# A change to a kernel

A Trainium2 kernel in Tile for eight cores. Each change is traced through the code before it is run; then its result is given, and at the end why.

## The inputs

From the reference program:

~~~python
D_MODEL = 2048
BATCH = 1
SEQ = 256
DEPTH = 2
GRID_W = 64
CTX_LEN = 256
ROT_DIM = 64
ROPE_THETA = 10000.0
EPS = 1e-6
BLOCK_Q = 128
MLA_HEADS = 6
MLA_NOPE = 128
MLA_ROPE = ROT_DIM
MLA_V = 128
MLA_Q_RANK = 512
MLA_KV_RANK = 256
NA_HEADS = 5
NA_DIM = 128
WIN_H = 8
WIN_W = 16
DIFF_HEADS = 5
DIFF_QK = ROT_DIM
DIFF_V = 2 * DIFF_QK
MLA_W = MLA_HEADS * MLA_V
NA_W = NA_HEADS * NA_DIM
DIFF_W = DIFF_HEADS * DIFF_V
MIX = MLA_W + NA_W + DIFF_W
IN_SIZES = (MLA_Q_RANK, MLA_KV_RANK, MLA_ROPE,
            NA_W, NA_W, NA_W,
            DIFF_HEADS * 2 * DIFF_QK, DIFF_HEADS * 2 * DIFF_QK, DIFF_W,
            MIX)
IN_WIDTH = int(sum(IN_SIZES))
IN_SPLITS = tuple(int(s) for s in np.cumsum(IN_SIZES)[:-1])
kernel_name = 'hybrid_mla_natten_diff_dit'
_drawn_inputs = setup_float32
def setup_float32(seed: int = 0) -> dict:
    key = jax.random.key(0)
    ks = jax.random.split(key, 20)
    def nrm(k, shape, s):
        return jax.random.normal(k, shape, jnp.float32) * s
    L, D = DEPTH, D_MODEL
    return {
        'x': nrm(ks[0], (BATCH, SEQ, D), 1.0),
        'c': nrm(ks[1], (BATCH, D), 1.0),
        'ctx': nrm(ks[2], (BATCH, CTX_LEN, D), 1.0),
        'c_ctx': nrm(ks[3], (D,), 1.0),
        'w_ada': nrm(ks[4], (L, D, 3 * D), 0.5 * D ** -0.5),
        'b_ada': nrm(ks[5], (L, 3 * D), 0.01),
        'norm_pre': 1.0 + nrm(ks[6], (L, D), 0.02),
        'norm_post': 1.0 + nrm(ks[7], (L, D), 0.02),
        'w_in': nrm(ks[8], (L, D, IN_WIDTH), D ** -0.5),
        'mla_q_norm': 1.0 + nrm(ks[9], (L, MLA_Q_RANK), 0.02),
        'mla_kv_norm': 1.0 + nrm(ks[10], (L, MLA_KV_RANK), 0.02),
        'w_uq': nrm(ks[11], (L, MLA_Q_RANK, MLA_HEADS * (MLA_NOPE + MLA_ROPE)), MLA_Q_RANK ** -0.5),
        'w_ukv': nrm(ks[12], (L, MLA_KV_RANK, MLA_HEADS * (MLA_NOPE + MLA_V)), MLA_KV_RANK ** -0.5),
        'na_rpb': nrm(ks[13], (L, NA_HEADS, 2 * WIN_H - 1, 2 * WIN_W - 1), 0.1),
        'diff_lq1': nrm(ks[14], (L, DIFF_QK), 0.1),
        'diff_lk1': nrm(ks[15], (L, DIFF_QK), 0.1),
        'diff_lq2': nrm(ks[16], (L, DIFF_QK), 0.1),
        'diff_lk2': nrm(ks[17], (L, DIFF_QK), 0.1),
        'diff_subln': 1.0 + nrm(ks[18], (L, DIFF_V), 0.02),
        'w_out': nrm(ks[19], (L, MIX, D), MIX ** -0.5),
    }
def setup_float32(seed=0):
    import zlib
    import numpy as np
    out = dict(_drawn_inputs(seed))
    spreads = {}
    factors = {'norm_pre': 4.555,
     'norm_post': 6.424,
     'mla_q_norm': 8.0,
     'mla_kv_norm': 8.0,
     'na_rpb': 8.0,
     'diff_subln': 7.524}
    for name, (base, spread) in spreads.items():
        noise = np.random.default_rng([zlib.crc32(name.encode()), seed]).standard_normal(out[name].shape)
        drawn = base * np.exp(spread * noise) if base else spread * noise
        out[name] = __import__('jax').numpy.asarray(drawn.astype(out[name].dtype))
    for name, factor in factors.items():
        out[name] = (out[name] * factor).astype(out[name].dtype)
    return out
def setup_inputs():
    return {k: jnp.asarray(v).astype(jnp.bfloat16) for k, v in setup_float32(0).items()}
~~~

## The kernel

This version passes the check below. Parts that the changes do not touch are left out, as marked.

~~~python
import math
import numpy as np
import concourse.bass as bass
from concourse import mybir
F32 = mybir.dt.float32
F32R = mybir.dt.float32r
F16 = mybir.dt.float16
BF = mybir.dt.bfloat16
AF = mybir.ActivationFunctionType
ALU = mybir.AluOpType
AX = mybir.AxisListType
GROUP = [list(range(8))]
# ... lines 13 to 46 left out
def kernel(tc, ins, outs):
# ... lines 48 to 52 left out
    pid = nc.partition_id()
    spid = apid = gpid = pid
    from contextlib import ExitStack
    with ExitStack() as es:
        P = es.enter_context(tc.sbuf_pool(name="persist", bufs=1))
        T = es.enter_context(tc.sbuf_pool(name="tmp", bufs=1))
        psA = es.enter_context(tc.psum_pool(name="psA", bufs=3))
        psS = es.enter_context(tc.psum_pool(name="psS", bufs=2))
        psT = es.enter_context(tc.psum_pool(name="psT", bufs=1))
        psO = es.enter_context(tc.psum_pool(name="psO", bufs=1))
        psM = es.enter_context(tc.psum_pool(name="psM", bufs=1))
        def pt(shape, dt, name):
            return P.tile(shape, dt, name=name, tag=name)
        def tt(shape, dt, name, bufs=None, tag=None):
            return T.tile(shape, dt, name=name, tag=tag or name) if bufs is None else T.tile(shape, dt, name=name, tag=tag or name, bufs=bufs)
        def gather1(dst, src, pattern):
            with tc.collective(replica_groups=GROUP, shared_outs=[dst], sems=1) as cc:
                (recv,) = cc.sems
                inc = cc.remote_dma_broadcast_einops(dst, src, remote_sem=recv, repeat=pattern)
                cc.wait_inc(recv, inc, acquire=[dst])
        open_block = []
        class Block:
            def __init__(self, outs_, n):
                self.cm = tc.collective(replica_groups=GROUP, shared_outs=outs_, sems=n)
            def __enter__(self):
                self.cc = self.cm.__enter__()
                self.left = list(self.cc.sems)
                open_block.append(self)
            def __exit__(self, *a):
                open_block.pop()
                return self.cm.__exit__(*a)
        def gather(dst, src, pattern):
            if not open_block:
                gather1(dst, src, pattern)
                return
            b = open_block[-1]
            recv = b.left.pop(0)
            inc = b.cc.remote_dma_broadcast_einops(dst, src, remote_sem=recv, repeat=pattern)
            b.cc.wait_inc(recv, inc, acquire=[dst])
        ET = mybir.EngineType
        startup = tc.manual_schedule(engines={ET.PE, ET.Activation, ET.DVE, ET.Pool, ET.SP})
        startup.__enter__()
        con = pt([128, 896], BF, "con")
        identB, flipB = con[:, 0:128], con[:, 128:256]
# ... lines 97 to 99 left out
        vr2 = pt([14, 128], BF, "vr2")
        xf = [P.tile([128, 2, 2048], BF, name=f"xf{h}", tag=("wo1", "Wa1")[h]) for h in range(2)]
        xr = [tt([128, 2, 256], BF, f"xr{h}", tag=("psq1", "psq2")[h]) for h in range(2)]
        trig = pt([128, 512], F32, "trig")
        cosT, sinT = trig[:, 0:256], trig[:, 256:512]
        lv = tt([1, 4, 2, 64], BF, "lv", tag="q1")
        nc.scalar.dma_start(out=ct[:, 0, :], in_=ins["c"][0].rearrange("(p k) -> p k", p=128))
        nc.scalar.dma_start(out=ct[:, 1, :], in_=ins["c_ctx"].rearrange("(p k) -> p k", p=128))
        nc.scalar.dma_start(out=con[:, 0:384], in_=table[:, 0:384])
        nc.scalar.dma_start(out=vr[0:4, :], in_=ins["norm_pre"].rearrange("l (t p) -> (l t) p", p=128))
        nc.scalar.preload_act_table_set("natural_log_exp_and_others")
        nc.gpsimd.dma_start(out=vr[4:8, :], in_=ins["norm_post"].rearrange("l (t p) -> (l t) p", p=128))
        for t in range(2):
            nc.gpsimd.dma_start(
                out=vr[8 + t : 20 : 2, :],
                in_=ins["b_ada"].rearrange("l (a r t p) -> (l a) r t p", a=3, r=8, t=2)[:, bass.ds(pid, 1), t, :].rearrange("a o p -> (a o) p"),
            )
# ... lines 117 to 123 stand in the diff
            nc.gpsimd.dma_start(out=vr2[10:14, :], in_=ins["mla_kv_norm"].rearrange("l (t p) -> (l t) p", p=128))
            nc.gpsimd.dma_start(out=trig[:], in_=table2[:, :])
            for i, nm in enumerate(("diff_lq1", "diff_lk1", "diff_lq2", "diff_lk2")):
                nc.gpsimd.dma_start(out=lv[:, i, :, :], in_=ins[nm].rearrange("(o l) d -> o l d", o=1))
        isB = pid // 5
        headA = pid - isB * pid
        pairB = isB * pid - isB * 5
        rpd = nc.dram_tensor("rpd", [2, 465], BF, kind="Internal")
        hid = nc.s_assert_within(headA, 0, 4, skip_runtime_bounds_check_because="pid below 5, else 0")
        for l in range(2):
            nc.gpsimd.dma_start(out=rpd[l : l + 1, :], in_=ins["na_rpb"][l, bass.ds(hid, 1)].rearrange("h a b -> h (a b)"))
        bg = tt([128, 4, 256], BF, "bg", tag="stg0")
        brev = pt([128, 4, 256], BF, "brev")
        def bias_loads():
            nc.sync.dma_start(out=con[:, 384:896], in_=table[:, 384:896])
            for l in range(2):
                for qr in range(4):
                    src = bass.AP(tensor=rpd, offset=l * 465 + (7 - qr) * 31 - 48, ap=[[1, 64], [31, 4], [1, 64]])
                    p0 = (qr % 2) * 64
                    nc.sync.dma_start(out=bg[p0 : p0 + 64, l * 2 + qr // 2, :].rearrange("p (a b) -> p a b", a=4), in_=src)
        def bias_make():
            nc.gpsimd.tensor_tensor(out=bg[:], in0=bg[:], in1=mask01.unsqueeze(1).broadcast_to([128, 4, 256]), op=ALU.mult)
# ... lines 146 to 155 stand in the diff
        def wload(out, in_, depth=2):
            d = nc.sync.dma_start(out=out, in_=in_)
            if len(chain) >= depth:
                tc.add_manual_dep(d.ins, chain[-depth].ins.name, mybir.DependencyInfo(mybir.DependencyClass.Sync, mybir.DependencyReason.DATA), reason="few weight loads in flight")
            chain.append(d)
        def load_ada(l, a, tile):
            wload(
                out=tile[:, :, a * 256 : a * 256 + 256],
# ... lines 164 to 181 stand in the diff
                off = off + pairB * 256
            lo_, hi_ = min(a_, b_), max(a_ + 512, b_ + 512)
            wcopy(l, i_ * 128, nc.s_assert_within(off, lo_, min(hi_, 6592), skip_runtime_bounds_check_because="column offset of the core's own block"), 128)
        upb = (pt([128, 4, 384], BF, "uqb"), pt([128, 2, 512], BF, "ukvb"))
        def cast_up(l):
# ... lines 187 to 206 stand in the diff
        load_ada(0, 1, wa[0])
        load_ada(0, 0, wa[0])
        load_x(0)
# ... lines 210 to 237 stand in the diff
        cf = pt([128, 16, 2], F32, "cf")
        nc.vector.tensor_copy(cf[:].rearrange("p k j -> p j k"), ct[:])
        def sigmoid(out, src, tmp):
            nc.scalar.activation(tmp, src, AF.Exp, scale=-1.0)
            nc.vector.tensor_scalar(out=tmp, in0=tmp, scalar1=1e18, scalar2=None, op0=ALU.min)
            nc.scalar.activation(tmp, tmp, AF.Ln, bias=1.0)
            nc.scalar.activation(out, tmp, AF.Exp, scale=-1.0)
        sgc = pt([128, 16, 2], F32, "sgc")
        ctmp = pt([128, 16, 2], F32, "ctmp")
        sigmoid(sgc[:], cf[:], ctmp[:])
        nc.vector.tensor_tensor(out=sgc[:], in0=sgc[:], in1=cf[:], op=ALU.mult)
# ... lines 249 to 254 stand in the diff
        nc.vector.tensor_copy(pv[:], pv_ps[:])
        adares = {nm: pt([128, n, 2, 2], F32, f"ada{nm}") for nm, n in (("0a", 2), ("0g", 1), ("1a", 2), ("1g", 1))}
        adaraw = {nm: pt([128, n * 2, 4], F32, f"adaraw{nm}") for nm, n in (("0a", 2), ("0g", 1), ("1a", 2), ("1g", 1))}
        gn = [pt([128, 2, 2], F32, f"gn{l}") for l in range(2)]
        m1 = pt([128, 2, 2], F32, "m1")
        def ada(l, parts, w, nm):
            n = len(parts)
            pa = psM.tile([128, n * 2, 4], F32, name="pa", tag="m")
            for i, a in enumerate(parts):
# ... lines 264 to 271 left out
            nc.vector.tensor_tensor(out=rf, in0=raw[:, :, 0:2], in1=raw[:, :, 2:4], op=ALU.add)
            for i, a in enumerate(parts):
                for t in range(2):
                    col = 8 + l * 6 + a * 2 + t
                    nc.vector.tensor_scalar(out=res[:, i, t, :], in0=res[:, i, t, :], scalar1=pv[:, col : col + 1], scalar2=None, op0=ALU.add)
            return res
        def modcols(l, res, m):
            for t in range(2):
                nc.vector.tensor_scalar(out=m[:, t, :], in0=res[:, 0, t, :], scalar1=1.0, scalar2=pv[:, l * 2 + t : l * 2 + t + 1], op0=ALU.add, op1=ALU.mult)
        def gatecols(l, res, gi, g):
            for t in range(2):
# ... lines 283 to 320 stand in the diff
                if c % 2:
# ... lines 322 to 335 stand in the diff
            for i in range(4):
                nc.vector.tensor_scalar(out=ssd[:, i, :], in0=identB, scalar1=ssq[:, i : i + 1], scalar2=None, op0=ALU.mult)
            st0b = psM.tile([128, 512], F32, name="st0b", tag="m")
# ... lines 339 to 372 stand in the diff
        yT = [pt([128, 512], F16, f"yT{h}") for h in range(2)]
        def send_h(hf, xn, m, sh):
            ho = tt([128, 2, 256], F16, "ho", tag="dt")
            j = 1 - hf
            nc.scalar.activation(ho[:, 0, :], xn[:, 0, :], AF.Identity, scale=m[:, 0, j : j + 1], bias=sh[:, 0, j : j + 1])
            nc.vector.tensor_scalar(out=ho[:, 1, :], in0=xn[:, 1, :], scalar1=m[:, 1, j : j + 1], scalar2=sh[:, 1, j : j + 1], op0=ALU.mult, op1=ALU.add)
            gather(hT[hf][:], ho[:].rearrange("p t r -> p (t r)"), "R p f -> S p R f")
        kT = pt([128, 2, 512], F32R, "kT")
        kR = pt([128, 512], F32R, "kR")
        Vt = pt([128, 4, 256], F16, "Vt")
        qn = [pt([128, 2, 256], F32R, f"qn{h}") for h in range(2)]
        sg = [pt([128, 2, 256], F16, f"sg{h}") for h in range(2)]
        def projT(l, hf, c0):
            ps = psA.tile([128, 256], F32, name="pj", tag="pj")
            wt, d0 = wcols(l, c0)
            for k in range(16):
# ... lines 389 to 409 stand in the diff
            if src_sb is None:
                qs = tt([128, 256], F32R, "ropeq")
                nc.scalar.activation(qs[:], src_ps, AF.Copy, scale=scale)
            else:
                qs = src_sb
            rp = psO.tile([128, 256], F32, name="rp", tag="o")
            nc.tensor.matmul(rp[:], rotR[:], qs[:] if src_sb is None else qs, start=True, stop=True)
            t1 = tt([128, 256], F32, "ropet1")
            nc.gpsimd.tensor_tensor(out=t1[:], in0=(qs[:] if src_sb is None else qs).bitcast(F32), in1=cosT, op=ALU.mult)
            t2 = tt([128, 256], F32, "ropet2")
            nc.vector.tensor_tensor(out=t2[:], in0=rp[:], in1=sinT, op=ALU.mult)
            for (o, p0, p1) in outs_:
                nc.gpsimd.tensor_tensor(out=o, in0=t1[p0:p1], in1=t2[p0:p1], op=ALU.add)
        def plainq(src_ps, scale, outs_):
            for (o, p0, p1) in outs_:
                nc.scalar.activation(o, src_ps[p0:p1], AF.Copy, scale=scale)
        def silu_g(l, hf, j, c0):
            ps = projT(l, hf, c0)
            e = tt([128, 256], F32, "sge")
            s = tt([128, 256], F32, "sgs")
            sigmoid(s[:], ps[:], e[:])
            nc.vector.tensor_tensor(out=sg[hf][:, j, :], in0=ps[:], in1=s[:], op=ALU.mult)
# ... lines 432 to 440 left out
        def transP(pn, n, PT, qt):
            tp = psT.tile([128, 4, 128], F16, name="ptp", tag="t")
# ... lines 443 to 451 left out
        def attend1(hf, j, scores, nm, pre=None):
            n = 256 if hf == 0 else 512
            PT = tt([128, 4, 256], F16, "PT", bufs=2)
            for qt in range(2):
                S = psS.tile([128, 512], F32, name="S", tag="S")
# ... lines 457 to 465 left out
        def na_attend(l, hf, pre=None):
            def scores(S, n, qt):
                q = qn[hf][:, 0, qt * 128 : qt * 128 + 128]
                nc.tensor.matmul(S[:, 0:n], q, kT[:, 0, 0:n], start=True, stop=hf == 0)
                if hf == 1:
                    nc.tensor.matmul(S[:, 256:512], flipB, brev[:, l * 2 + qt, :], start=False, stop=True)
            attend1(hf, 0, scores, "n", pre)
        def mla_attend(hf, j, pre=None):
            def scores(S, n, qt):
                nc.tensor.matmul(S[:, 0:n], qn[hf][:, j, qt * 128 : qt * 128 + 128], kT[:, j, 0:n], start=True, stop=False)
                nc.tensor.matmul(S[:, 0:n], qm[hf][:, j, qt * 128 : qt * 128 + 128], kR[:, 0:n], start=False, stop=True)
            attend1(hf, j, scores, "m", pre)
        def diff_attend(l, hf, pre=None):
            n = 256 if hf == 0 else 512
            PT = tt([128, 4, 256], F16, "PT", bufs=2)
            for qt in range(2):
                pr = []
                for j in range(2):
                    S = psS.tile([128, 512], F32, name="S", tag="S")
# ... lines 485 to 519 left out
        def mla_kv(l, hf):
            ck = latnorm(l, lat[l, hf][:, 7, :], 10 + 2 * l, 2, "k")
            for j in range(2):
                ps = psA.tile([128, 256], F32, name="pj", tag="pj")
                for k in range(2):
                    nc.tensor.matmul(ps[:], ukv[l][:, k, j * 256 : j * 256 + 128], ck[:, k, :], start=k == 0, stop=k == 1)
                nc.scalar.copy(kT[:, j, sl(hf)], ps[:])
            for rt in range(2):
                ps = psA.tile([128, 256], F32, name="pj", tag="pj")
                for k in range(2):
                    nc.tensor.matmul(ps[:], ck[:, k, rt * 128 : rt * 128 + 128], ukv[l][:, k, :].rearrange("p (j t c) -> p j t c", j=2, t=2)[:, :, 1, :], start=k == 0, stop=k == 1)
                nc.scalar.copy(Vt[:, hf * 2 + rt, :], ps[:])
        msc = 192.0 ** -0.5
        def mla_q(l, hf):
            cq = latnorm(l, lat[l, hf][:, 5:7, :].rearrange("p a b -> p (a b)"), 2 + 4 * l, 4, "q")
            for j in range(3):
                ps = psA.tile([128, 256], F32, name="pj", tag="pj")
                for k in range(4):
                    nc.tensor.matmul(ps[:], uq[l][:, k, j * 128 : j * 128 + 128], cq[:, k, :], start=k == 0, stop=k == 3)
                if j < 2:
                    nc.scalar.activation(qn[hf][:, j, :], ps[:], AF.Copy, scale=msc)
                else:
                    halves = [(qm[hf][0:64, 0, :], 0, 64), (qm[hf][64:128, 1, :], 64, 128)]
                    (rope if hf == 1 else plainq)(ps, msc, halves) if hf == 0 else rope(ps[:], msc, halves)
# ... lines 544 to 546 left out
        def armA_v(l, hf):
            for rt in range(2):
                pv_ = psA.tile([128, 256], F32, name="pj", tag="pj")
                for k in range(16):
                    o_ = (k % 2) * 256 + rt * 128
# ... lines 552 to 565 stand in the diff
            nc.tensor.matmul(ps[:], dupR[:], kr[:], start=True, stop=True)
            if hf == 1:
# ... lines 568 to 574 stand in the diff
                ps = psA.tile([128, 256], F32, name="pj", tag="pj")
                for s in range(16):
                    nc.tensor.matmul(ps[:], wo[l][:, s, t * 128 : t * 128 + 128], yA[hf][:, s // 2, (s % 2) * 256 : (s % 2) * 256 + 256], start=s == 0, stop=s == 15)
                yo.append(ps)
            return yo
        wres = [pt([128, 2, 256], F32, f"wres{h}") for h in range(2)]
        stsend = [pt([1, 3, 256], F32, "stsend")] * 2
        stgs = [None, None]
        def post_sums(l, hf):
            yo = outproj(l, hf)
            j = 1 - hf
            nq = 3 if l == 0 else 1
            w, sts = wres[hf], stsend[hf]
            sq = [tt([128, 2, 256], F32R, f"psq{i}") for i in range(nq)]
            for t in range(2):
                nc.scalar.activation(sq[0][:, t, :], yo[t][:], AF.Square)
                nc.vector.tensor_scalar(out=w[:, t, :], in0=yo[t][:], scalar1=gn[l][:, t, j : j + 1], scalar2=None, op0=ALU.mult)
            if l == 0:
                nc.scalar.activation(sq[2][:], w[:], AF.Square)
                nc.vector.tensor_tensor(out=sq[1][:], in0=w[:], in1=xT[hf][:], op=ALU.mult)
            stp = psS.tile([128, 512], F32, name="S", tag="S")
            stp2 = psS.tile([128, 512], F32, name="S", tag="S") if l == 0 else None
            for i in range(nq):
                dst = (stp if i < 2 else stp2)[:, (i % 2) * 256 : (i % 2) * 256 + 256]
                rowstat(dst, sq[i])
                nc.vector.tensor_copy(sts[:, i, :], dst[0:1, :])
        def post_gather(l, hf):
# ... lines 602 to 614 stand in the diff
            rsq(ry[:], tot[:, 0:256], 1.0 / 2048)
            r2 = None
            if l == 0:
                q1 = tt([128, 256], F32, "q1")
                nc.vector.tensor_tensor(out=q1[:], in0=tot2[:, 0:256], in1=ry[:], op=ALU.mult)
                nc.vector.scalar_tensor_tensor(out=q1[:], in0=tot[:, 256:512], scalar=2.0, in1=q1[:], op0=ALU.mult, op1=ALU.add)
                nc.vector.tensor_tensor(out=q1[:], in0=q1[:], in1=ry[:], op=ALU.mult)
                nc.vector.tensor_tensor(out=q1[:], in0=q1[:], in1=s0[:, sl(hf)], op=ALU.add)
                r2 = tt([128, 256], F32, "r2")
                rsq(r2[:], q1[:], 1.0 / 2048)
            xn = tt([128, 2, 256], F32, "xnew", tag="xn")
            nc.vector.tensor_tensor(out=xn[:], in0=w[:], in1=ry[:].unsqueeze(1).broadcast_to([128, 2, 256]), op=ALU.mult)
            nc.vector.tensor_tensor(out=xT[hf][:], in0=xn[:], in1=xT[hf][:], op=ALU.add)
            return xT[hf], r2
        def ada_gate0():
            gatecols(0, ada(0, (2,), wa[0], "0g"), 0, gn[0])
# ... lines 631 to 645 stand in the diff
        with tc.If(pid < 5) as cmp:
# ... lines 647 to 654 stand in the diff
        with cmp.Else():
            armB_kv(0, 0)
            mla_q(0, 0)
            mla_attend(0, 0, lambda: silu_g(0, 0, 0, 768))
            mla_attend(0, 1, lambda: silu_g(0, 0, 1, 896))
# ... lines 660 to 676 stand in the diff
            mla_attend(1, 1, lambda: silu_g(0, 1, 1, 896))
# ... lines 678 to 717 stand in the diff
        xb = tt([128, 2, 256], BF, "xb", tag="dt")
        nc.vector.tensor_copy(xb[:], xn[:])
        fp = psT.tile([128, 2, 256], BF, name="fp", tag="t")
        for t in range(2):
            for rt in range(2):
# ... lines 723 to 730 stand in the diff
                in_=fin[:, :, rt * 256 : rt * 256 + 256],
            )
        rest.__exit__(None, None, None)
~~~

## The check

Each version is built for the chip and then run in the instruction-level simulator with its race detector on. The run must end, and the outputs must be finite and agree with the reference within bounds. A version can fail by a data race, a semaphore race, a deadlock, NaN or inf, wrong values, a read of memory that it has not written, or a refusal by the build. The simulator fills memory that was never written with NaN and refuses most reads of bytes that still belong to an earlier tile. Tile gives a tile its slot at its first write; tiles of one tag take their slots in the order in which the code first writes them, while other ready work may be reordered; a deadlock over slots is found when the kernel is built. The race detector takes semaphore waits and drains, with what follows from them, as order. Queue order serves between TensorE's matmuls and transposes, except in the row-tile case below; on another engine it does not order a compute instruction's write after an earlier compute instruction's read, whatever the distance. It also counts as data races, when nothing orders them, two engines on one PSUM bank and 32-partition quadrant, reads included; two matmuls from different row tiles of one tiling mode into one bank and quadrant; and two Pool instructions in which different Q7 cores both read or both write the same 16 partitions, the cores being counted from each operand's start partition. A wait on an engine's compute instruction covers its earlier compute instructions. Most reads of SBUF or PSUM bytes last written under another tensor's name are refused, padding included.

## Change 1, to the kernel above

~~~diff
--- before.py
+++ after.py
@@ -117,7 +117,8 @@
         for hf, nm in enumerate(("ctx", "x")):
             nc.gpsimd.dma_start(out=xr[hf][:], in_=ins[nm][0][:, bass.ds(pid * 256, 256)].rearrange("(t p) d -> p t d", p=128))
         def load_x(hf):
-            wload(out=xf[hf][:], in_=ins[("ctx", "x")[hf]][0].rearrange("(t p) d -> p t d", p=128))
+            for t in range(2):
+                wload(out=xf[hf][:, t, :], in_=ins[("ctx", "x")[hf]][0, t * 128 : t * 128 + 128, :])
         def late_loads():
             nc.gpsimd.dma_start(out=vr2[0:2, :], in_=ins["diff_subln"][:, :])
             nc.gpsimd.dma_start(out=vr2[2:10, :], in_=ins["mla_q_norm"].rearrange("l (t p) -> (l t) p", p=128))
@@ -146,10 +147,10 @@
             nc.gpsimd.tensor_tensor(out=brev[:], in0=bg[:], in1=maskadd.unsqueeze(1).broadcast_to([128, 4, 256]), op=ALU.add)
         wa = [pt([128, 16, 768], BF, "wa") for _ in range(1)]
         Wa = [pt([128, 16, 512], BF, "Wa0"), None]
-        Wb = [pt([128, 16, 576], BF, "Wb0"), None]
+        Wb = [pt([128, 16, 512], BF, "Wb0"), None]
         def wcols(l, c0, n=128):
             return (Wa[l], c0) if c0 < 512 else (Wb[l], c0 - 512)
-        wo = [pt([128, 16, 256], BF, "wo0"), None]
+        wo = [None, None]
         uq = [None, None]
         ukv = [None, None]
         chain = []
@@ -164,18 +165,15 @@
                 in_=ins["w_ada"][l, :, bass.ds(spid * 256 + a * 2048, 256)].rearrange("(p k) c -> p k c", p=128),
             )
         SLOT_A = (1472, 3392, 2112, 4032, 832, 2752, 5440, 6080)
-        SLOT_B = (0, 128, 2112, 4032, 832, 2752, 4672, 4800)
-        KR0 = 1024
+        SLOT_B = (0, 128, 768, 4032, 832, 2752, 4672, 4800)
+        KR0 = 256
         def wcopy(l, dst, off, n):
             t_, d_ = wcols(l, dst)
             wload(out=t_[:, :, d_ : d_ + n], in_=ins["w_in"][l, :, bass.ds(off, n)].rearrange("(k p) c -> p k c", p=128))
         def load_slot(l, i_):
             if l == 1 and Wb[1] is None:
-                Wb[1] = P.tile([128, 16, 576], BF, name="Wb1", tag="wa")
+                Wb[1] = P.tile([128, 16, 512], BF, name="Wb1", tag="wa")
                 Wa[1] = pt([128, 16, 512], BF, "Wa1")
-            if i_ == 8:
-                wcopy(l, KR0, 768, 64)
-                return
             a_, b_ = SLOT_A[i_], SLOT_B[i_]
             off = headA * 128 + isB * (b_ - a_) + a_
             if i_ in (0, 1, 6, 7):
@@ -187,20 +185,18 @@
             uq[l] = pt([128, 4, 384], F32R, "uq")
             ukv[l] = pt([128, 2, 512], F32R, "ukv")
             nc.gpsimd.tensor_copy(ukv[l][:], upb[1][:])
-            nc.gpsimd.tensor_copy(uq[l][:], upb[0][:])
+            heads = upb[0][:].rearrange("p k (j c) -> p k j c", j=2)
+            for (d, n, c) in ((0, 128, 0), (256, 64, 128)):
+                for j in range(2):
+                    nc.gpsimd.tensor_copy(uq[l][:, :, d + j * n : d + j * n + n], heads[:, :, j, c : c + n])
         def load_up(l):
             uqb, ukvb = upb
             gb = nc.s_assert_within(pairB, 0, 2, skip_runtime_bounds_check_because="0 below 5, then 0 to 2")
             nc.sync.dma_start(out=ukvb[:], in_=ins["w_ukv"][l, :, bass.ds(gb * 512, 512)].rearrange("(k p) c -> p k c", p=128))
-            for (dst, off, n) in ((0, 0, 128), (128, 192, 128), (256, 128, 64), (320, 320, 64)):
-                nc.sync.dma_start(
-                    out=uqb[:, :, dst : dst + n],
-                    in_=ins["w_uq"][l, :, bass.ds(gb * 384 + off, n)].rearrange("(k p) c -> p k c", p=128),
-                )
+            nc.sync.dma_start(out=uqb[:], in_=ins["w_uq"][l, :, bass.ds(gb * 384, 384)].rearrange("(k p) c -> p k c", p=128))
         def load_wout(l):
             w = ins["w_out"]
-            if l == 1:
-                wo[1] = pt([128, 16, 256], BF, "wo1")
+            wo[l] = pt([128, 16, 256], BF, f"wo{l}")
             wload(out=wo[l][:, 0:10:2, :], in_=w[l, 768:1408, :].rearrange("(r p) c -> p r c", p=128))
             wload(out=wo[l][:, 1:10:2, :], in_=w[l, 1408:2048, :].rearrange("(r p) c -> p r c", p=128))
             wload(out=wo[l][:, 10:16, :], in_=w[l, 0:768, :].rearrange("(r p) c -> p r c", p=128))
@@ -210,28 +206,23 @@
         load_slot(0, 0)
         load_slot(0, 1)
         load_x(1)
-        load_slot(0, 8)
-        load_slot(0, 2)
-        load_slot(0, 3)
+        for i_ in (2, 3):
+            load_slot(0, i_)
         load_up(0)
         load_ada(0, 2, wa[0])
         for i_ in (4, 5, 6, 7):
             load_slot(0, i_)
         bias_loads()
-        identH = pt([128, 128], F16, "identH")
-        nc.vector.tensor_copy(identH[:], identB)
-        rotR = pt([128, 128], F32R, "rotR")
-        nc.vector.tensor_copy(rotR[:], con[:, 256:384])
-        dupR = pt([64, 128], F32R, "dupR")
-        for i in range(2):
-            nc.vector.tensor_copy(dupR[:, i * 64 : i * 64 + 64], con[0:64, 0:64])
-        onesR = pt([128, 128], F32R, "onesR")
-        nc.vector.memset(onesR[:].bitcast(F32), 1.0)
-        ones8 = pt([128, 128], F32, "ones8")
-        nc.vector.memset(ones8[:], 1.0)
+        qm = [pt([128, 2, 256], F32R, f"qm{h}") for h in range(2)]
         epsc = pt([128, 1], F32, "epsc")
         nc.vector.memset(epsc[:], EPS)
-        qm = [pt([128, 2, 256], F32R, f"qm{h}") for h in range(2)]
+        wrm = pt([128, 256], BF, "wrm")
+        nc.vector.memset(wrm[:], 1.0)
+        def keep_warm(n):
+            wps = psO.tile([128, 256], F32, name="wps", tag="o")
+            for _ in range(n):
+                nc.tensor.matmul(wps[:], wrm[:, 0:128], wrm[:], start=True, stop=True)
+        keep_warm(40)
         def rsq(out, src, scale):
             nc.scalar.activation(out, src, AF.Ln, scale=scale, bias=epsc[: out.shape[0]])
             nc.scalar.activation(out, out, AF.Exp, scale=-0.5)
@@ -249,6 +240,17 @@
         s4 = pt([128, 16, 4], F16, "s4")
         nc.vector.tensor_copy(s4[:, :, 0:2], sgc[:])
         nc.vector.tensor_tensor(out=s4[:, :, 2:4], in0=sgc[:], in1=s4[:, :, 0:2], op=ALU.subtract)
+        identH = pt([128, 128], F16, "identH")
+        nc.vector.tensor_copy(identH[:], identB)
+        rotR = pt([128, 128], F32R, "rotR")
+        nc.vector.tensor_copy(rotR[:], con[:, 256:384])
+        dupR = pt([64, 128], F32R, "dupR")
+        for i in range(2):
+            nc.vector.tensor_copy(dupR[:, i * 64 : i * 64 + 64], con[0:64, 0:64])
+        onesR = pt([128, 128], F32R, "onesR")
+        nc.vector.memset(onesR[:].bitcast(F32), 1.0)
+        ones8 = pt([128, 128], F32, "ones8")
+        nc.vector.memset(ones8[:], 1.0)
         pv_ps = psM.tile([128, 20], BF, name="pvps", tag="m")
         nc.tensor.transpose(pv_ps[:], vr[:], identB[0:20, 0:20])
         pv = pt([128, 20], F32, "pv")
@@ -283,38 +285,55 @@
                 nc.vector.tensor_scalar(out=g[:, t, :], in0=res[:, gi, t, :], scalar1=pv[:, 4 + l * 2 + t : 5 + l * 2 + t], scalar2=None, op0=ALU.mult)
         a0 = ada(0, (1, 0), wa[0], "0a")
         modcols(0, a0, a0[:, 0])
+        keep_warm(20)
         mall = pt([128, 8, 2, 2, 2], F32, "mall")
+        lat = {}
+        def lat_tile(l, hf):
+            if l == 0:
+                lat[l, hf] = P.tile([128, 8, 512], F16, name=f"lat0{hf}", tag=("wo0", "wo1")[hf])
+            elif hf == 0:
+                both = P.tile([128, 2, 8, 512], F16, name="lat1", tag="Wa0")
+                lat[1, 0], lat[1, 1] = both[:, 0], both[:, 1]
+        lat_tile(0, 0)
+        lat_tile(0, 1)
+        first = Block([mall[:], lat[0, 0][:], lat[0, 1][:]], 3)
+        first.__enter__()
         gather(mall[:].rearrange("p r a t j -> p r (a t j)"), a0[:].rearrange("p a t j -> p (a t j)"), "R p f -> S p R f")
         ssq = pt([128, 4], F32, "ssq")
         rrow = pt([128, 4], F32, "rrow")
-        rhi = pt([128, 4], BF, "rhi")
+        hT = [pt([128, 8, 512], F16, f"hT{h}") for h in range(2)]
+        yA = list(hT)
+        ssp = pt([128, 2], F32, "ssp")
+        dgs = [tt([128, 2, 2, 128], F16, f"dg{h}", tag=("xn", "dt")[h]) for h in range(2)]
+        rhi = pt([128, 4], F16, "rhi")
         rlo = pt([128, 4], F32, "rlo")
         rh32 = pt([128, 4], F32, "rh32")
-        hT = [pt([128, 8, 512], F16, f"hT{h}") for h in range(2)]
-        yA = hT
-        def make_h(hf):
+        def h_stats(hf):
             c2 = slice(hf * 2, hf * 2 + 2)
             junk = tt([128, 2048], BF, "junk", tag="lnq")
             junk2 = tt([128, 2048], BF, "junk2", tag="lsqq")
-            dg = tt([128, 2, 2, 128], BF, "dg", tag="xn")
             nc.scalar.activation(junk[:], xf[hf][:, 0, :], AF.Square, accum_out=ssq[:, hf * 2 : hf * 2 + 1])
+            nc.scalar.activation(junk[:, 0:1024], xf[hf][:, 1, 0:1024], AF.Square, accum_out=ssp[:, 0:1])
             nc.vector.scalar_tensor_tensor(
-                out=junk2[:], in0=xf[hf][:, 1, :], scalar=1.0, in1=xf[hf][:, 1, :], op0=ALU.mult, op1=ALU.mult,
-                accum_out=ssq[:, hf * 2 + 1 : hf * 2 + 2],
+                out=junk2[:, 0:1024], in0=xf[hf][:, 1, 1024:2048], scalar=1.0, in1=xf[hf][:, 1, 1024:2048], op0=ALU.mult, op1=ALU.mult,
+                accum_out=ssp[:, 1:2],
             )
+            nc.vector.tensor_tensor(out=ssq[:, hf * 2 + 1 : hf * 2 + 2], in0=ssp[:, 0:1], in1=ssp[:, 1:2], op=ALU.add)
             rsq(rrow[:, c2], ssq[:, c2], 1.0 / 2048)
             nc.vector.tensor_copy(rhi[:, c2], rrow[:, c2])
+            for rt in range(2):
+                nc.vector.tensor_scalar(out=dgs[hf][:, rt, 0, :], in0=identB, scalar1=rrow[:, hf * 2 + rt : hf * 2 + rt + 1], scalar2=None, op0=ALU.mult)
             nc.vector.tensor_copy(rh32[:, c2], rhi[:, c2])
             nc.vector.tensor_tensor(out=rlo[:, c2], in0=rrow[:, c2], in1=rh32[:, c2], op=ALU.subtract)
             for rt in range(2):
-                for i, v in enumerate((rh32, rlo)):
-                    nc.vector.tensor_scalar(out=dg[:, rt, i, :], in0=identB, scalar1=v[:, hf * 2 + rt : hf * 2 + rt + 1], scalar2=None, op0=ALU.mult)
+                nc.vector.tensor_scalar(out=dgs[hf][:, rt, 1, :], in0=identB, scalar1=rlo[:, hf * 2 + rt : hf * 2 + rt + 1], scalar2=None, op0=ALU.mult)
+        def h_build(hf):
             j = 1 - hf
             for c in range(16):
                 ps = psA.tile([128, 256], F32, name="pj", tag="pj") if c % 5 < 3 else psS.tile([128, 256], F32, name="S", tag="S")
                 for rt in range(2):
                     for i in range(2):
-                        nc.tensor.matmul(ps[:, rt * 128 : rt * 128 + 128], xf[hf][:, rt, c * 128 : c * 128 + 128], dg[:, rt, i, :], start=i == 0, stop=i == 1)
+                        nc.tensor.matmul(ps[:, rt * 128 : rt * 128 + 128], xf[hf][:, rt, c * 128 : c * 128 + 128], dgs[hf][:, rt, i, :], start=i == 0, stop=i == 1)
                 t = c % 2
                 dst = hT[hf][:, c // 2, t * 256 : t * 256 + 256]
                 sc, sh = mall[:, c // 2, 0, t, j : j + 1], mall[:, c // 2, 1, t, j : j + 1]
@@ -322,14 +341,11 @@
                     nc.vector.tensor_scalar(out=dst, in0=ps[:], scalar1=sc, scalar2=sh, op0=ALU.mult, op1=ALU.add)
                 else:
                     nc.scalar.activation(dst, ps[:], AF.Identity, scale=sc, bias=sh)
-        make_h(0)
+        h_stats(0)
+        h_build(0)
         late_loads()
         for h in range(2):
             nc.gpsimd.memset(qm[h][:].bitcast(F32), 0.0)
-        pv_ps2 = psM.tile([128, 14], BF, name="pvps2", tag="m")
-        nc.tensor.transpose(pv_ps2[:], vr2[:], identB[0:14, 0:14])
-        pv2 = pt([128, 14], F32, "pv2")
-        nc.vector.tensor_copy(pv2[:], pv_ps2[:])
         s0 = pt([128, 512], F32, "s0")
         def make_s0():
             ssd = tt([128, 4, 128], F32, "ssd", tag="w")
@@ -339,34 +355,40 @@
             for i in range(4):
                 nc.tensor.matmul(st0b[:, i * 128 : i * 128 + 128], ones8[:], ssd[:, i, :], start=True, stop=True)
             nc.vector.tensor_copy(s0[:], st0b[:])
-        lp = tt([1, 2, 2, 64], F32, "lp", tag="ry")
-        nc.vector.tensor_tensor(out=lp[:, 0], in0=lv[:, 0], in1=lv[:, 1], op=ALU.mult)
-        nc.vector.tensor_tensor(out=lp[:, 1], in0=lv[:, 2], in1=lv[:, 3], op=ALU.mult)
-        ls = pt([1, 4], F32, "ls")
-        nc.vector.reduce_sum(ls[:], lp[:].rearrange("o a l d -> o (a l) d"), axis=AX.X)
-        le = pt([1, 4], F32, "le")
-        nc.scalar.activation(le[:], ls[:], AF.Exp)
+        pv2 = pt([128, 14], F32, "pv2")
+        lamc = pt([128, 2], F32, "lamc")
+        sublnc = pt([128, 2], F32, "sublnc")
+        xT = []
         lm = pt([1, 2], F32, "lm")
         li = [0.8 - 0.6 * math.exp(-0.3 * i) for i in range(2)]
-        nc.vector.tensor_tensor(out=lm[:], in0=le[:, 0:2], in1=le[:, 2:4], op=ALU.subtract)
-        for l in range(2):
-            nc.vector.tensor_scalar(out=lm[:, l : l + 1], in0=lm[:, l : l + 1], scalar1=float(li[l]), scalar2=None, op0=ALU.add)
-        lam_ps = psM.tile([128, 2], F32, name="lamps", tag="m")
-        nc.tensor.matmul(lam_ps[:], ones8[0:1, :], lm[:], start=True, stop=True)
-        lamc = pt([128, 2], F32, "lamc")
-        nc.vector.tensor_copy(lamc[:], lam_ps[:])
-        sublnc = pt([128, 2], F32, "sublnc")
-        for l in range(2):
-            nc.vector.tensor_scalar(out=sublnc[:, l : l + 1], in0=pv2[:, l : l + 1], scalar1=float(1.0 - li[l]), scalar2=None, op0=ALU.mult)
-        xT = []
-        for hf in range(2):
-            tp = psT.tile([128, 2, 256], BF, name="xtp", tag="t")
-            for t in range(2):
-                for rt in range(2):
-                    nc.tensor.transpose(tp[:, t, rt * 128 : rt * 128 + 128], xr[hf][:, rt, t * 128 : t * 128 + 128], identB)
-            x_ = pt([128, 2, 256], F32, f"xT{hf}")
-            nc.vector.tensor_copy(x_[:], tp[:])
-            xT.append(x_)
+        def small_work():
+            pv_ps2 = psM.tile([128, 14], BF, name="pvps2", tag="m")
+            nc.tensor.transpose(pv_ps2[:], vr2[:], identB[0:14, 0:14])
+            nc.vector.tensor_copy(pv2[:], pv_ps2[:])
+            lp = tt([1, 2, 2, 64], F32, "lp", tag="ry")
+            nc.vector.tensor_tensor(out=lp[:, 0], in0=lv[:, 0], in1=lv[:, 1], op=ALU.mult)
+            nc.vector.tensor_tensor(out=lp[:, 1], in0=lv[:, 2], in1=lv[:, 3], op=ALU.mult)
+            ls = pt([1, 4], F32, "ls")
+            nc.vector.reduce_sum(ls[:], lp[:].rearrange("o a l d -> o (a l) d"), axis=AX.X)
+            le = pt([1, 4], F32, "le")
+            nc.scalar.activation(le[:], ls[:], AF.Exp)
+            nc.vector.tensor_tensor(out=lm[:], in0=le[:, 0:2], in1=le[:, 2:4], op=ALU.subtract)
+            for l in range(2):
+                nc.vector.tensor_scalar(out=lm[:, l : l + 1], in0=lm[:, l : l + 1], scalar1=float(li[l]), scalar2=None, op0=ALU.add)
+        def small_work2():
+            lam_ps = psM.tile([128, 2], F32, name="lamps", tag="m")
+            nc.tensor.matmul(lam_ps[:], ones8[0:1, :], lm[:], start=True, stop=True)
+            nc.vector.tensor_copy(lamc[:], lam_ps[:])
+            for l in range(2):
+                nc.vector.tensor_scalar(out=sublnc[:, l : l + 1], in0=pv2[:, l : l + 1], scalar1=float(1.0 - li[l]), scalar2=None, op0=ALU.mult)
+            for hf in range(2):
+                tp = psT.tile([128, 2, 256], BF, name="xtp", tag="t")
+                for t in range(2):
+                    for rt in range(2):
+                        nc.tensor.transpose(tp[:, t, rt * 128 : rt * 128 + 128], xr[hf][:, rt, t * 128 : t * 128 + 128], identB)
+                x_ = pt([128, 2, 256], F32, f"xT{hf}")
+                nc.vector.tensor_copy(x_[:], tp[:])
+                xT.append(x_)
         def rowstat(dst_ps, sq, n=2):
             for t in range(n):
                 nc.tensor.matmul(dst_ps, onesR[:], sq[:, t, :], start=t == 0, stop=t == n - 1)
@@ -389,21 +411,16 @@
                 m_ = 64 if c0 == KR0 else 128
                 nc.tensor.matmul(ps[0:m_, :], wt[:, k, d0 : d0 + m_], hT[hf][:, k // 2, (k % 2) * 256 : (k % 2) * 256 + 256], start=k == 0, stop=k == 15)
             return ps
-        lat = {}
-        def lat_tile(l, hf):
-            if l == 0:
-                lat[l, hf] = P.tile([128, 8, 512], F16, name=f"lat0{hf}", tag=("wo1", "Wa1")[hf])
-            elif hf == 0:
-                both = P.tile([128, 2, 8, 512], F16, name="lat1", tag="Wa0")
-                lat[1, 0], lat[1, 1] = both[:, 0], both[:, 1]
-        def shared_slots(l, hf):
+        def shared_slots(l, hf, mid=None, late=None):
             lo = tt([128, 512], F16, "lo", bufs=2, tag="pn")
             for i in range(2):
                 ps = projT(l, hf, i * 128)
                 nc.scalar.copy(kT[:, i, sl(hf)], ps[:])
                 nc.vector.tensor_copy(lo[:, i * 256 : i * 256 + 256], ps[:])
-            if l == 0:
-                lat_tile(l, hf)
+                if mid and i == 0:
+                    mid()
+            if late:
+                late()
             dst = lat[l, hf]
             gather(dst if l else dst[:], lo[:], "R p f -> S p R f")
         def rope(src_ps, scale, outs_, src_sb=None):
@@ -552,14 +569,17 @@
                     nc.tensor.matmul(pv_[:], hT[hf][:, k // 2, o_ : o_ + 128], Wa[l][:, k, 256:512], start=k == 0, stop=k == 15)
                 nc.vector.tensor_copy(Vt[:, hf * 2 + rt, :], pv_[:])
         def armA_q(l, hf):
-            nc.scalar.activation(qn[hf][:, 0, :], projT(l, hf, 512)[:], AF.Copy, scale=128.0 ** -0.5)
             halves = [(qm[hf][0:64, 0, :], 0, 64), (qm[hf][64:128, 1, :], 64, 128)]
             ps = projT(l, hf, 640)
             if hf == 1:
                 rope(ps[:], 0.125, halves)
             else:
                 plainq(ps, 0.125, halves)
+            nc.scalar.activation(qn[hf][:, 0, :], projT(l, hf, 512)[:], AF.Copy, scale=128.0 ** -0.5)
         def armB_kv(l, hf):
+            armB_kr(l, hf)
+            mla_kv(l, hf)
+        def armB_kr(l, hf):
             kr = tt([64, 256], F32R, "krraw", tag="r2")
             nc.scalar.copy(kr[:], projT(l, hf, KR0)[0:64, :])
             ps = psA.tile([128, 256], F32, name="pj", tag="pj")
@@ -568,7 +588,6 @@
                 rope(ps[:], 1.0, [(kR[:, sl(hf)], 0, 128)])
             else:
                 nc.scalar.copy(kR[:, sl(hf)], ps[:])
-            mla_kv(l, hf)
         def outproj(l, hf):
             yo = []
             for t in range(2):
@@ -602,13 +621,14 @@
             nq = 3 if l == 0 else 1
             sts = stsend[hf]
             stg = stgs[hf]
-            gather(stg[:, 0:nq, :].rearrange("p a b -> p (a b)"), sts[:, 0:nq, :].rearrange("p a b -> p (a b)"), "R p f -> S (R p) f")
+            dst = stg[:, 0:nq, :].rearrange("p a b -> p (a b)") if l == 0 else stl[:]
+            gather(dst, sts[:, 0:nq, :].rearrange("p a b -> p (a b)"), "R p f -> S (R p) f")
         def post_rest(l, hf):
             nq = 3 if l == 0 else 1
             w, stg = wres[hf], stgs[hf]
             tot = psS.tile([128, 512], F32, name="S", tag="S")
             tot2 = psS.tile([128, 512], F32, name="S", tag="S") if l == 0 else None
-            nc.tensor.matmul(tot[:, 0 : min(nq, 2) * 256], ones8[0:8, :], stg[:, 0 : min(nq, 2), :].rearrange("p a b -> p (a b)"), start=True, stop=True)
+            nc.tensor.matmul(tot[:, 0 : min(nq, 2) * 256], ones8[0:8, :], (stg[:, 0:2, :].rearrange("p a b -> p (a b)") if l == 0 else stl[:]), start=True, stop=True)
             if l == 0:
                 nc.tensor.matmul(tot2[:, 0:256], ones8[0:8, :], stg[:, 2, :], start=True, stop=True)
             ry = tt([128, 256], F32, "ry")
@@ -631,15 +651,19 @@
         def ada_next():
             modcols(1, ada(1, (1, 0), wa[0], "1a"), m1)
             gatecols(1, ada(1, (2,), wa[0], "1g"), 0, gn[1])
+        shared_slots(0, 0, lambda: h_stats(1))
+        keep_warm(10)
+        h_build(1)
+        seen = pt([128, 8], F16, "seen")
+        shared_slots(0, 1, small_work, lambda: nc.gpsimd.tensor_copy(seen[:].unsqueeze(2), lat[0, 0][:, :, 0:1]))
+        first.__exit__(None, None, None)
+        small_work2()
+        ada_gate0()
+        cast_up(0)
+        bias_make()
         startup.__exit__(None, None, None)
         rest = tc.manual_schedule(engines={ET.SP, ET.Pool})
         rest.__enter__()
-        shared_slots(0, 0)
-        make_h(1)
-        shared_slots(0, 1)
-        ada_gate0()
-        cast_up(0)
-        bias_make()
         for a_ in (1, 0, 2):
             load_ada(1, a_, wa[0])
         load_up(1)
@@ -647,8 +671,8 @@
             armA_v(0, 0)
             armA_q(0, 0)
             armA_k(1)
+            diff_attend(0, 0, lambda: silu_g(0, 0, 1, 896))
             na_attend(0, 0, lambda: silu_g(0, 0, 0, 768))
-            diff_attend(0, 0, lambda: silu_g(0, 0, 1, 896))
             armA_q(0, 1)
             armA_v(0, 1)
             ada_next()
@@ -660,17 +684,20 @@
             armB_kv(0, 1)
             mla_q(0, 1)
             ada_next()
-        for i_ in (0, 1, 2, 3):
-            load_slot(1, i_)
         load_wout(0)
-        for i_ in (4, 5, 6, 7, 8):
+        for i_ in range(8):
             load_slot(1, i_)
         load_wout(1)
+        stgs[0] = tt([8, 3, 256], F32, "stgs0", tag="stg0")
+        stgs[1] = tt([8, 3, 256], F32, "stgs1", tag="lsqq")
+        stl = pt([8, 256], F32, "stl")
+        lat_tile(1, 0)
+        big = Block([hT[0][:], stgs[0][:], hT[1][:], stgs[1][:], lat[1, 0], lat[1, 1], stl[:]], 10)
         gather(yA[0][:], yT[0][:], "R p f -> S p R f")
         cast_up(1)
         with tc.If(pid < 5) as cmp:
+            diff_attend(0, 1, lambda: silu_g(0, 1, 1, 896))
             na_attend(0, 1, lambda: silu_g(0, 1, 0, 768))
-            diff_attend(0, 1, lambda: silu_g(0, 1, 1, 896))
             post_sums(0, 0)
         with cmp.Else():
             mla_attend(1, 0, lambda: silu_g(0, 1, 0, 768))
@@ -678,40 +705,50 @@
             post_sums(0, 0)
         make_s0()
         a1 = adares["1a"]
-        def next_h(hf):
-            xn, r2 = post_rest(0, hf)
+        def next_h(hf, got=None):
+            xn, r2 = got or post_rest(0, hf)
             hn = tt([128, 2, 256], F32, "xn")
             nc.vector.tensor_tensor(out=hn[:], in0=xn[:], in1=r2[:].unsqueeze(1).broadcast_to([128, 2, 256]), op=ALU.mult)
             send_h(hf, hn, m1, a1[:, 1])
-        lat_tile(1, 0)
-        stgs[0] = tt([8, 3, 256], F32, "stgs0", tag="stg0")
-        stgs[1] = tt([8, 3, 256], F32, "stgs1", tag="lsqq")
-        with Block([stgs[0][:], yA[1][:], hT[0][:], stgs[1][:], lat[1, 0]], 7):
-            post_gather(0, 0)
-            gather(yA[1][:], yT[1][:], "R p f -> S p R f")
-            next_h(0)
-            post_sums(0, 1)
-            post_gather(0, 1)
-            shared_slots(1, 0)
+        rest.__exit__(None, None, None)
+        exch = tc.manual_schedule(engines={ET.PE, ET.Activation, ET.DVE, ET.Pool, ET.SP})
+        exch.__enter__()
+        big.__enter__()
+        post_gather(0, 0)
+        gather(yA[1][:], yT[1][:], "R p f -> S p R f")
+        next_h(0)
+        post_sums(0, 1)
+        post_gather(0, 1)
+        rest_x = []
+        shared_slots(1, 0, lambda: rest_x.append(post_rest(0, 1)))
+        next_h(1, rest_x[0])
+        with tc.If(pid < 5) as cmp:
             armA_v(1, 0)
-            next_h(1)
-            shared_slots(1, 1)
+        with cmp.Else():
+            armB_kv(1, 0)
+        shared_slots(1, 1)
+        exch.__exit__(None, None, None)
+        rest = tc.manual_schedule(engines={ET.SP, ET.Pool})
+        rest.__enter__()
         with tc.If(pid < 5) as cmp:
             armA_k(1)
             armA_q(1, 1)
             def vg():
                 armA_v(1, 1)
-                silu_g(1, 1, 0, 768)
-            na_attend(1, 1, vg)
-            diff_attend(1, 1, lambda: silu_g(1, 1, 1, 896))
+                silu_g(1, 1, 1, 896)
+            diff_attend(1, 1, vg)
+            na_attend(1, 1, lambda: silu_g(1, 1, 0, 768))
         with cmp.Else():
-            armB_kv(1, 0)
-            armB_kv(1, 1)
+            armB_kr(1, 1)
+            silu_g(1, 1, 0, 768)
+            silu_g(1, 1, 1, 896)
+            mla_kv(1, 1)
             mla_q(1, 1)
-            mla_attend(1, 0, lambda: silu_g(1, 1, 0, 768))
-            mla_attend(1, 1, lambda: silu_g(1, 1, 1, 896))
-        gather(yA[1][:], yT[1][:], "R p f -> S p R f")
-        stgs[1] = tt([8, 3, 256], F32, "stgs2", tag="stg0")
+            mla_attend(1, 0)
+            mla_attend(1, 1)
+        nc.gpsimd.tensor_copy(seen[:].unsqueeze(2), lat[1, 1][:, :, 0:1])
+        gather(yA[0][:], yT[1][:], "R p f -> S p R f")
+        yA[0], yA[1] = hT[1], hT[0]
         post_sums(1, 1)
         post_gather(1, 1)
         xn, _ = post_rest(1, 1)
@@ -723,8 +760,9 @@
                 nc.tensor.transpose(fp[:, rt, t * 128 : t * 128 + 128], xb[:, t, rt * 128 : rt * 128 + 128], identB)
         fo = tt([128, 512], BF, "fo", tag="dsq")
         nc.vector.tensor_copy(fo[:], fp[:].rearrange("p a b -> p (a b)"))
-        fin = pt([128, 8, 512], BF, "hT0")
-        gather(fin[:], fo[:], "R p f -> S p R f")
+        fin = hT[1][:].bitcast(BF)
+        gather(fin, fo[:], "R p f -> S p R f")
+        big.__exit__(None, None, None)
         for rt in range(2):
             nc.sync.dma_start(
                 out=outs[0][0, rt * 128 : rt * 128 + 128, :].rearrange("p (r d) -> p r d", r=8),
~~~

### Trace

1. The hunks in order.
   - `load_x`: two half loads per `xf` tile.
   - `Wb` goes from 576 to 512 columns; `wo[0]` is created later.
   - `SLOT_B[2]` becomes 768, `KR0` becomes 256, and slot 8 goes.
   - `load_up` makes one copy of `w_uq`; `cast_up` permutes the heads.
   - Constants move down; `wrm` and `keep_warm` (tag "o") are new.
   - `lat_tile(0, ·)` uses tags "wo0" and "wo1". `first` is a block of 3 semaphores.
   - `make_h` splits into `h_stats` and `h_build`, with fp16 `dgs` (tags "xn", "dt").
   - The small work goes into two functions; `shared_slots` gains hooks.
   - `armB_kv` is split; `stl` is new; `seen` is new.
   - Startup now covers both layer-0 `shared_slots`. `load_wout(0)` precedes the layer-1 slots.
   - `big` has 10 semaphores, spans two schedules, and `fin` is a bitcast of `hT[1]`.

2. Do the weight columns still agree? The cumulative widths give rope at 768, NA q 832, k 1472, v 2112, diff q 2752, k 3392, v 4032, gate 4672. On arm B slot 2 has `off = isB * (768 - 2112) + 2112 = 768`, and it fills columns 256 to 383 of `Wa`. `projT(l, hf, KR0)` gives `wcols(l, 256)` = `(Wa, 256)`, with `m_` = 64, so columns 256 to 319 hold the rope key. Arm A takes V through `Wa[l][:, k, 256:512]`, not through `projT` at 256. The assert bounds are 768 to 2624; A's largest offset is 2112 + 512 = 2624. The highest column used is 896 + 128 - 512 = 512 in `Wb`. This agrees.

3. Does `cast_up` put the heads as before? `upb[0]` is viewed with j = 2, c = 192. The copies give 0:128 from head 0 c 0:128, 128:256 from head 1, 256:320 and 320:384 from c 128:192. The old DMA list gave (0, 0), (128, 192), (256, 128), (320, 320), which is the same. All Pool operands start at partition 0.

4. `h_stats`: `ssp[:, 0:1]` comes from ScalarE on columns 0:1024, `ssp[:, 1:2]` from VectorE on 1024:2048, and their sum is row tile 1's square sum. `rhi` is fp16, and `identB * rrow` rounded to fp16 equals `rhi` on the diagonal; `rlo` is at most about 2^-11 of a value near 1, so fp16 holds it well. `dgs` is 2*2*128*2 = 1024 bytes, within "xn" (2048) and "dt" (1024). The bf16-by-fp16 matmul pairs the types that `projT` pairs already. It holds.

5. `keep_warm` writes `wps` from `wrm`, which VectorE memsets first. Nobody reads `wps`; `rp` later takes the slot of tag "o", and its matmul is on TensorE too, where the Trainium skill's PSUM page says writes land in issue order. Closed.

6. Does `first` close a cycle? `lat[0, 1]` has tag "wo1", the tag of `xf[0]`, and `h_build(0)` reads `xf[0]` after `mall`, whose gather is in the block. If entering claimed the slot of `lat[0, 1]`, the entry would wait for `h_build(0)`, which waits for `mall`. Tile gives the slot at the first write, which is the gather in `shared_slots(0, 1)`, after `h_build(0)`. So the printed rule gives no cycle; whether entering counts as a write is not printed.

7. Then what keeps a peer from writing "wo1" while `xf[0]` is still being read? Before the second gather `late()` runs `nc.gpsimd.tensor_copy(seen[:].unsqueeze(2), lat[0, 0][:, :, 0:1])`, which reads all 8 rows. A peer sends its row of `lat[0, 0]` only from `lo`, copied after `projT(0, 0)`, which follows `h_build(0)` on that peer's TensorE. Matmuls complete in program order, so every peer's reads of `xf[0]` have ended. The ScalarE and VectorE reads feed `rrow`, then `dgs`, then the matmuls, so they are covered. `lat[0, 0]` itself sits in "wo0", which nothing used before.

8. The count of `first`: `mall`, `lat[0, 0]`, `lat[0, 1]` = 3. `big`: `post_gather(0, 0)`, `yA[1]`, `next_h(0)`, `post_gather(0, 1)`, `lat[1, 0]`, `next_h(1)`, `lat[1, 1]`, `yA[0]`, `post_gather(1, 1)`, `fin` = 10. `gather(yA[0][:], yT[0][:])` runs before `big.__enter__()`, so it takes `gather1`. No semaphore serves twice within one block.

9. Buffers rewritten inside `big`.
   - `hT[1]` by `next_h(1)`: sent after `post_rest(0, 1)` has all peers' sums, which follow their `outproj(0, 1)`.
   - `hT[0]` by `gather(yA[0][:], yT[1][:])`: it follows `seen` on `lat[1, 1]`. A peer sends that after `shared_slots(1, 1)`, behind `armA_v(1, 0)` or `armB_kv(1, 0)` on its TensorE, and nothing printed later reads `hT[0]` as h.
   - `hT[1]` by `fin`: it follows all peers' final sums, hence their attention; `outproj` then reads `yA[1]` = `hT[0]` after the swap.
   - `stl` is a fresh tile, read only after its gather.

10. Slots held by `big`: `stgs[1]` has tag "lsqq", and `mla_q(1, 1)` presumably takes that tag again before `big.__exit__`. The last printed read of `stgs[1]` is `post_rest(0, 1)`, and layer 1 uses `stl`, so the slot is free unless the exit touches its outs. `lat1` in "Wa0" follows layer 0's last `projT`. `wo0` follows layer 0's latent reads, as `load_wout(0)` stands after the If.

11. Other order: `r2` from `post_rest(0, 1)` is used in `next_h(1)` before `krraw` takes tag "r2". `shared_slots` writes `kT` and arm B's `mla_kv` rewrites it afterwards, in both layers. `silu_g` for j = 0 and 1 runs on both arms. `pv2`, `lm`, `lamc` and `xT` are filled before their readers. `identH` and `rotR` are made before their first use.

12. Weighing: no certain fault appears. The riskiest new access is the remote write of `lat[0, 1]` into the bytes of `xf[0]`, closed by the `seen` copy. What remains open is the builder's treatment of outs at block entry and of a block across If branches and schedules; a slot deadlock would be the likeliest failure. The forecast is a pass.

Verdict before the run: it passes the check (chance of passing: 66 in 100).

### Result

The version deadlocked.

~~~text
concourse.bass_interp.DeadlockException: Deadlock detected!
Tile lat01_360 (needed by I-362, InstRemoteDMABroadcastHostgenTriggerAnt from kernel.py::78) is waiting for a slot of tag 'wo1' of pool 'persist' (bufs=1); all of that tag's slots are held by xf0_128.
Tile pj_421 (needed by I-422, InstMatmult from kernel.py::336) is waiting for a slot of tag 'pj' (without tag= or offset=, a tile's tag is its name) of pool 'psA' (bufs=3); all of that tag's slots are held by pj_391, pj_397, pj_403.
If the tiles on a line above must be live at the same time, raise bufs= for their tag or give some of them another tag.
Core 0, ins I-363, InstRegisterAlu from kernel.py::78 deadlocked waiting for instruction I-362, InstRemoteDMABroadcastHostgenTriggerAnt from kernel.py::78 to start in instruction I-363
Core 0, ins I-364, InstRemoteDMABroadcastHostgenTriggerAnt from kernel.py::90 deadlocked waiting for instruction I-362, InstRemoteDMABroadcastHostgenTriggerAnt from kernel.py::78 to complete in instruction I-364
Core 0, ins I-364, InstRemoteDMABroadcastHostgenTriggerAnt from kernel.py::90 deadlocked waiting for instruction I-363, InstRegisterAlu from kernel.py::78 to start in instruction I-364
Core 0, ins I-365, InstRemoteWaitInc from kernel.py::91 deadlocked waiting for instruction I-362, InstRemoteDMABroadcastHostgenTriggerAnt from kernel.py::78 to complete in instruction I-365
Core 0, ins I-365, InstRemoteWaitInc from kernel.py::91 deadlocked waiting for instruction I-364, InstRemoteDMABroadcastHostgenTriggerAnt from kernel.py::90 to complete in instruction I-365
Core 0, ins I-396, InstActivation from kernel.py::343 deadlocked waiting for instruction I-365, InstRemoteWaitInc from kernel.py::91 to complete in instruction I-396
Core 0, ins I-396, InstActivation from kernel.py::343 deadlocked waiting for instruction I-362, InstRemoteDMABroadcastHostgenTriggerAnt from kernel.py::78 to complete in instruction I-396
[cut]
~~~

## Trying a fix

Step 6 describes this cycle but dismisses it. I-362 comes from line 78, the entry of `first`. It needs a slot for `lat01`, so entering counts as the first write. Its tag 'wo1' is held by `xf0`, which `h_build(0)` still reads. I-396 (line 343, an activation of `h_build`) waits for I-365, the wait for `mall`, whose send I-364 waits for I-362. The `pj` line follows from that stall. The change set it off by opening one block over all three buffers before `h_build(0)`. A repair that keeps the block of three must give `lat[0, 1]` bytes that are free at the entry. Tag "Wa1" has 16384 bytes and `xf1` fills 8192, so one tile there can hold both. That adds no space and keeps the block of three.

~~~diff
--- before.py
+++ after.py
@@ -99,5 +99,6 @@
         vr = pt([20, 128], BF, "vr")
         vr2 = pt([14, 128], BF, "vr2")
-        xf = [P.tile([128, 2, 2048], BF, name=f"xf{h}", tag=("wo1", "Wa1")[h]) for h in range(2)]
+        xw = P.tile([128, 2, 8, 512], F16, name="xw", tag="Wa1")
+        xf = [P.tile([128, 2, 2048], BF, name="xf0", tag="wo1"), xw[:, 0].rearrange("p (t a) b -> p t (a b)", t=2).bitcast(BF)]
         xr = [tt([128, 2, 256], BF, f"xr{h}", tag=("psq1", "psq2")[h]) for h in range(2)]
         trig = pt([128, 512], F32, "trig")
@@ -291,5 +292,5 @@
         def lat_tile(l, hf):
             if l == 0:
-                lat[l, hf] = P.tile([128, 8, 512], F16, name=f"lat0{hf}", tag=("wo0", "wo1")[hf])
+                lat[l, hf] = xw[:, 1] if hf else P.tile([128, 8, 512], F16, name="lat00", tag="wo0")[:]
             elif hf == 0:
                 both = P.tile([128, 2, 8, 512], F16, name="lat1", tag="Wa0")
@@ -297,5 +298,5 @@
         lat_tile(0, 0)
         lat_tile(0, 1)
-        first = Block([mall[:], lat[0, 0][:], lat[0, 1][:]], 3)
+        first = Block([mall[:], lat[0, 0], lat[0, 1]], 3)
         first.__enter__()
         gather(mall[:].rearrange("p r a t j -> p r (a t j)"), a0[:].rearrange("p a t j -> p (a t j)"), "R p f -> S p R f")
@@ -423,5 +424,5 @@
                 late()
             dst = lat[l, hf]
-            gather(dst if l else dst[:], lo[:], "R p f -> S p R f")
+            gather(dst, lo[:], "R p f -> S p R f")
         def rope(src_ps, scale, outs_, src_sb=None):
             if src_sb is None:
~~~

The entry then needs only `mall`, the unused "wo0" and half of a tile already placed by `load_x(1)`, so it no longer waits for `h_build(0)`. `Wa1` is loaded after the layer-0 latent reads, as in the passing kernel. New risks are the bitcast view and a shared output in half a tile, which `lat1` already uses. The larger risk is a hidden fault in `big`: `stgs[1]` under "lsqq", or its span across If arms. Chance of passing: 62 in 100.

The patched version passed the check.

The run confirms that the entry of `first` can own all three buffers before `h_build(0)` once `lat[0, 1]` has bytes of its own; the patched version was not run on a chip. It cures the fault and keeps the block of three. It gives up an overlap: `Wa[1]` must again wait for layer 0's reads of `lat[0, 1]`. The `seen` copy before the second gather no longer guards `xf[0]`; dropping it was not tried.

## Why change 1 failed

Entering a block already demands slots for all its shared outs, sent to or not: the message puts a remote trigger that needs a slot at line 78, which is `self.cc = self.cm.__enter__()`. The slot's earlier holder must therefore be releasable without any gather of that block. Before the change `mall` had its own collective, and `lat_tile` stood in `shared_slots` just before the gather, so no `mall` wait depended on a latent slot.

On a chip. The build stops while the instructions are being ordered, so no program exists and nothing reaches a chip.

The trace in hindsight. Step 6 went wrong. It described this circle, then closed it with "Tile gives the slot at the first write, which is the gather in `shared_slots(0, 1)`". It assumed that entering a block touches none of its outs, while admitting that this "is not printed"; step 12 repeated the doubt and still forecast a pass.

The printed code pointed the other way: the outs go in as `shared_outs=outs_` when the collective is made, and the entry precedes every send.

Step 7's ordering through `seen` answered a race over "wo1" that the failing build never reached, and in the patched version `lat[0, 1]` no longer lies in those bytes, so no run tested it. Step 8's counts, 3 and 10, are right, but a count of semaphores says nothing about slots. The doubt in steps 10 and 12 about `big` did not come true: its lines are unchanged in the patched version, which passed.

To carry over. When several gathers are merged into one collective block, take every tile in `shared_outs` as needing its slot at the block's entry. Check that the slot's previous holder can be released without any gather of that same block.
